# A change to a kernel

A Trainium2 kernel in Tile. Each change is traced through the code before it is run; then its result is given, and at the end why.

## The inputs

From the reference program:

~~~python
D_MODEL = 1024
BATCH = 1
SEQ = 512
DEPTH = 2
N_HEADS = 16
HEAD_DIM = D_MODEL // N_HEADS
D_FF = -(-8 * D_MODEL // (3 * 256)) * 256
N_A_LAYERS = DEPTH // 2
N_B_LAYERS = DEPTH - N_A_LAYERS
BLOCK = 128
ROPE_THETA = 10000.0
NORM_EPS = 1e-6
DILATED_BRANCHES = ((128, 1), (512, 4), (2048, 16))
N_A_LAYERS_2 = DEPTH // 2
N_B_LAYERS_2 = DEPTH - N_A_LAYERS_2
HG_HEADS = 8
HG_DIM = D_MODEL // HG_HEADS
HG_CHUNK = 32
SW_Q_HEADS = 16
SW_KV_HEADS = 4
SW_HEAD_DIM = D_MODEL // SW_Q_HEADS
SW_GROUP = SW_Q_HEADS // SW_KV_HEADS
SW_WINDOW = 128
REL_BUCKETS = 32
REL_MAX_DIST = 128
FFN_DIM = 2816
CONV_WIDTH = 3
ALPHA = (2.0 * DEPTH) ** 0.25
BETA = (8.0 * DEPTH) ** -0.25
LN_EPS = 1e-5
RMS_EPS = 1e-6
_drawn_inputs = setup_inputs
def setup_inputs(seed=0):
    out = dict(first_inputs(seed))
    for name, value in second_inputs(seed + 1).items():
        if name != "x":
            out[name + "_2"] = value
    return out
def setup_inputs(seed=0):
    import zlib
    import numpy as np
    out = dict(_drawn_inputs(seed))
    spreads = {}
    factors = {'norm_mix': 3.402,
     'norm_kv': 8.0,
     'norm_ffn': 3.038,
     'norm_final': 2.821,
     'hgrn_lb_logits_2': 4.947,
     'hgrn_gnorm_w_2': 29.438,
     'swa_sinks_2': 31.274,
     'rel_bias_2': 4.545,
     'ffn_conv_b_2': 8.0}
    for name, (base, spread) in spreads.items():
        noise = np.random.default_rng([zlib.crc32(name.encode()), seed]).standard_normal(out[name].shape)
        drawn = base * np.exp(spread * noise) if base else spread * noise
        out[name] = __import__('jax').numpy.asarray(drawn.astype(out[name].dtype))
    for name, factor in factors.items():
        out[name] = (out[name] * factor).astype(out[name].dtype)
    return out
~~~

## The kernel

This version passes the check below. Parts that the changes do not touch are left out, as marked.

~~~python
import math
from itertools import chain
import numpy as np
import concourse.bass as bass
from concourse import mybir
F32 = mybir.dt.float32
F32R = mybir.dt.float32r
I32 = mybir.dt.int32
U8 = mybir.dt.uint8
AF = mybir.ActivationFunctionType
ALU = mybir.AluOpType
PSUM = bass.MemoryType.PSUM
P = 128
S = 512
KT = 8
FT = 22
CHUNKS = ((0, 8), (8, 7), (15, 7))
ALPHA = 4.0 ** 0.25
LATE = 4
# ... lines 20 to 25 stand in the diff
def plan():
    out = []
    def cols(w, m, ks=range(KT), gain=None):
        out.append((w, [(k, m) for k in ks], gain))
    def rows(w, c, gain=None):
        for k0 in (0, 4):
            out.append((w, [(k, cc) for k in range(k0, k0 + 4) for cc in (c, c + 1)], gain))
    def late_out(w):
        for m in range(8):
            cols(w, m, range(LATE))
        for m0 in range(0, 8, LATE_M):
            out.append((w, [(k, m) for m in range(m0, m0 + LATE_M) for k in range(LATE, KT)], None))
    def gated(wa, ca, wb, cb, wd):
        for f0, nf in CHUNKS:
            for f in range(f0, f0 + nf):
                cols(wa, ca + f)
                cols(wb, cb + f)
            for m in range(8):
                cols(wd, m, range(f0, f0 + nf))
    for s in range(4):
        for c in (0, 1):
            cols("qkv", 2 * s + c)
        for c in (0, 1):
            cols("qkv", 8 + 2 * s + c)
        rows("qkv", 16 + 2 * s)
    late_out("o_a")
    gated("gate0", 0, "up0", 0, "down0")
# ... lines 53 to 59 stand in the diff
    gated("gate1", 0, "up1", 0, "down1")
    for g in range(5):
        if g:
            rows("hg_in", 14 + 2 * g)
            for c in (0, 1):
                cols("hg_in", 22 + 2 * g + c)
        if g < 4:
            for part in (0, 8):
                for c in (0, 1):
                    cols("hg_in", part + 2 * g + c)
    late_out("hg_out")
    gated("fi0", 0, "fi0", FT, "fo0")
    cols("skv", 0)
    rows("skv", 2)
    cols("skv", 1)
    for m in range(8):
        cols("swq", m)
# ... lines 77 to 134 left out
def _lay_out(x, norm_mix, w_qkv_a, w_o_a, norm_kv, w_kv, w_q_b, w_o_b, norm_ffn, w_gate, w_up, w_down,
# ... lines 136 to 138 left out
    mats = {
        "qkv": w_qkv_a[0], "o_a": w_o_a[0], "kv": w_kv, "q_b": w_q_b[0], "o_b": w_o_b[0],
# ... lines 141 to 148 left out
    for i, (name, tiles, _) in enumerate(blocks):
        m = mats[name]
        for t, (k, c) in enumerate(tiles):
            w[i, :, t * P:(t + 1) * P] = m[k * P:(k + 1) * P, c * P:(c + 1) * P]
    rows = {
# ... lines 154 to 157 left out
    for l in (0, 1):
        rows[f"ln_mix_g{l}"], rows[f"ln_mix_b{l}"] = ln_mix_g_2[l], ln_mix_b_2[l]
        rows[f"ln_ffn_g{l}"], rows[f"ln_ffn_b{l}"] = ln_ffn_g_2[l], ln_ffn_b_2[l]
        rows[f"cb{l}"] = ffn_conv_b_2[l]
        for t in range(3):
            rows[f"cw{l}{t}"] = ffn_conv_w_2[l, t]
    v = np.zeros((P, NVEC), np.float32)
    for n, (o, wd) in VOFF.items():
        v[:, o:o + wd] = rows[n].reshape(wd, P).T
    return {
        "xT": np.ascontiguousarray(x[0].T.reshape(KT, P, S).transpose(1, 0, 2)),
# ... lines 169 to 174 left out
    def next(self):
        self.i += 1
        return self.items[self.i % len(self.items)]
class Prog:
    def __init__(self, tc, A, out, stop=None):
        self.tc, self.nc, self.A, self.out, self.stop = tc, tc.nc, A, out, stop
    def defer(self, f):
        self.pend.append(f)
    def flush(self):
        pend, self.pend = self.pend, []
        for f in pend:
            f()
    def mm(self, out, l, r, start, stop=False):
        self.nc.tensor.matmul(out, lhsT=l, rhs=r, start=start, stop=True, skip_group_check=True)
    def warm(self, n):
        for _ in range(n):
            self.mm(self.bank[0][:, 0:P], self.ones, self.ones, True)
# ... lines 192 to 197 left out
    def w_dma(self, i):
        if i >= len(self.blocks):
            return
        nc, (name, tiles, gain) = self.nc, self.blocks[i]
        n = len(tiles) * P
        st = self.ring.tile([P, 1024], F32, name="wst", bufs=2)
        nc.sync.dma_start(out=st[:, 0:n], in_=self.A["w"][i, :, 0:n])
        if gain:
            k0 = tiles[0][0]
            nk = len(set(k for k, _ in tiles))
            g = self.vec(gain)[:, k0:k0 + nk]
            v = st[:, 0:n].rearrange("p (k c) -> p k c", k=nk)
            nc.gpsimd.tensor_tensor(out=v, in0=v, in1=g.unsqueeze(2).to_broadcast([P, nk, n // nk]), op=ALU.mult)
        self.staged[i] = st
    def w_room(self, pool, n):
        self.rooms.append((pool.tile([P, 1024], F32R, name=f"whi{n}", bufs=1), pool.tile([P, 1024], F32R, name=f"wlo{n}", bufs=1)))
    def w_hi(self):
# ... lines 215 to 218 left out
        while self.n_dma <= i:
# ... lines 220 to 222 left out
        self.split[i] = self.rooms.pop(0)
        self.nc.scalar.activation(out=self.split[i][0][:, 0:n], in_=self.staged[i][:, 0:n], func=AF.Copy)
    def w_lo(self, eng=None):
# ... lines 226 to 230 left out
        st, (hi, lo) = self.staged.pop(i), self.split[i]
        (eng or self.nc.vector).tensor_tensor(out=lo[:, 0:n], in0=st[:, 0:n], in1=hi[:, 0:n].bitcast(F32), op=ALU.subtract)
        while self.n_dma <= i + 2:
# ... lines 234 to 238 left out
        assert self.blocks[i][0] == name and i < self.n_lo, (i, self.blocks[i][0], name)
        return self.split[i]
    def w_free(self, n=1):
        for _ in range(n):
            self.rooms.append(self.split.pop(min(self.split)))
    def w_done(self, n, evac):
        self.w_free(n)
        for _ in range(n):
            self.w_hi()
        evac()
        for _ in range(n):
            self.w_lo()
    def mm3(self, out, lh, ll, rh, rl, start):
# ... lines 252 to 258 stand in the diff
            self.mm3(bank, hi[:, c], lo[:, c], rhs[0][:, k, :], rhs[1][:, k, :], t == 0)
# ... lines 260 to 266 stand in the diff
        for t, k in enumerate(ks):
            c = slice(t * P, (t + 1) * P)
            for (hi, lo), bank in zip(wa, banks):
                self.mm3(bank, hi[:, c], lo[:, c], rhs[0][:, k, :], rhs[1][:, k, :], t == 0)
            if mid and k == 6:
                mid()
        self.w_done(len(names), lambda: [evac(bank) for bank, evac in zip(banks, evacs)])
        yield
    def first_cols(self, names, rhs, banks, evacs, scaled=None, late=False):
        none = lambda bank: None
        yield from self.cols_n(names[:2], range(KT), rhs, banks[:2], (none, none))
        third = self.cols(names[2], range(KT), rhs, banks[2], none)
# ... lines 279 to 281 left out
        yield from third
# ... lines 283 to 285 left out
        for bank, evac in zip(banks, evacs):
            evac(bank)
        self.flush()
    def rows(self, name, lhs, banks, evac, grain=16):
        wb = [self.w_next(name), self.w_next(name)]
        for i in range(4):
            if i % 2 == 0:
                bank = banks.next()
            out = bank[:, 256 * (i % 2):256 * (i % 2) + 256]
            ts = slice(i * P, (i + 1) * P)
            for k in range(KT):
                hi, lo = wb[k // 4]
                c = slice((k % 4) * 256, (k % 4 + 1) * 256)
                xh, xl = lhs[0][:, k, ts], lhs[1][:, k, ts]
                self.mm(out, xh, hi[:, c], k == 0 and i % 2 == 0)
                self.mm(out, xl, hi[:, c], False)
                self.mm(out, xh, lo[:, c], False)
                if (k + 1) % grain == 0 and (i % 2 == 0 or k + 1 < KT):
                    yield
            if i % 2:
                ev = lambda: (evac(i - 1, bank[:, 0:256]), evac(i, bank[:, 256:512]))
                if i == 3:
                    self.w_done(2, ev)
                else:
                    ev()
                yield
    def half_unit(self, blk, rhs, bank, own=False):
        hi, lo = blk
        def f(k, cs):
            c = slice(k * P, (k + 1) * P)
# ... lines 316 to 318 left out
    def late_a(self, name, rhs, banks, evac, grain=4):
        for m in range(8):
            yield from self.cols(name, range(LATE), rhs, banks.next(), lambda b, m=m: evac(m, b), grain)
    def late_b(self, name, rhs, banks, evac, n=8 // LATE_M):
        for m0 in range(0, n * LATE_M, LATE_M):
            blk = self.w_next(name)
            for j in range(LATE_M):
                bank = banks.next()
                u = self.late_unit(blk, j, rhs, bank)
                for k in range(KT - LATE):
                    u(k, slice(0, S))
                if j == LATE_M - 1:
                    self.w_done(1, lambda: evac(m0 + j, bank))
                else:
                    evac(m0 + j, bank)
            yield
        self.flush()
    def late_ln(self, name, rhs, banks):
        def evac(m, bank):
            self.add_alpha(m, bank)
            self.ln_shift(m, banks)
        yield from self.late_a(name, rhs, banks, evac, 2 if name == "swo" else 4)
    def late_end(self, name, rhs, g, b):
        run(self.late_b(name, rhs, Ring(self.bank[0:6]), self.ln_add, 1))
        blks = [self.w_next(name) for _ in range(3)]
        units = [(LATE_M + LATE_M * i + j, KT - LATE, lambda bank, i=i, j=j: self.late_unit(blks[i], j, rhs, bank))
# ... lines 345 to 347 left out
    def late_unit(self, blk, j, rhs, bank):
        hi, lo = blk
        def f(k, cs):
            t = (KT - LATE) * j + k
            c = slice(t * P, (t + 1) * P)
            self.mm3(bank[:, 0:cs.stop - cs.start], hi[:, c], lo[:, c], rhs[0][:, LATE + k, cs], rhs[1][:, LATE + k, cs], k == 0)
        return f
    def weave(self, lin, n_lin, side, n_side, lead=0):
        done = 0
        for _ in range(lead):
            next(lin, None)
        for j in range(n_lin):
            next(lin, None)
            while done < n_side * (j + 1) // n_lin:
                next(side, None)
# ... lines 363 to 371 stand in the diff
        for h in (0, 1):
            own, oth = slice(64 * h, 64 * h + 64), slice(64 - 64 * h, 128 - 64 * h)
            nc.scalar.activation(out=t["sk"][h][own], in_=src[own], func=AF.Copy)
            self.defer(lambda h=h, own=own, oth=oth: nc.vector.tensor_tensor(
                out=t["sk"][h][oth], in0=src[own], in1=t["sk"][h][own].bitcast(F32), op=ALU.subtract))
    def pair_q(self, t, src):
        nc = self.nc
        for h in (0, 1):
            own, oth = slice(64 * h, 64 * h + 64), slice(64 - 64 * h, 128 - 64 * h)
            nc.scalar.activation(out=t["sq"][h][own], in_=src[own], func=AF.Copy)
            nc.vector.tensor_copy(out=t["sq"][h][oth], in_=src[own])
            self.defer(lambda h=h, own=own: nc.vector.tensor_tensor(
                out=t["ql"][own], in0=src[own], in1=t["sq"][h][own].bitcast(F32), op=ALU.subtract))
    def scores(self, out, t, h, lhs, ks, qs, start):
        own = slice(64 * h, 64 * h + 64)
        a = (t["sk"][h][:, ks], t["sq"][h][:, qs]), (t["sk"][h][own, ks], t["ql"][own, qs])
        for i, (k, q) in enumerate(a):
            self.mm(out, *((k, q) if lhs == "k" else (q, k)), start and i == 0)
    def split_act(self, dst, j, src, gain=None):
        nc = self.nc
        hi, lo = dst[0][:, j, :], dst[1][:, j, :]
        if gain is None:
            nc.scalar.activation(out=hi, in_=src, func=AF.Copy)
            self.defer(lambda: nc.vector.tensor_tensor(out=lo, in0=src, in1=hi.bitcast(F32), op=ALU.subtract))
        else:
            nc.scalar.activation(out=hi, in_=src, func=AF.Copy, scale=gain)
            self.defer(lambda: nc.vector.scalar_tensor_tensor(out=lo, in0=src, scalar=gain, in1=hi.bitcast(F32),
                                                              op0=ALU.mult, op1=ALU.subtract))
    def square_sum(self, m, src, eng):
# ... lines 401 to 403 left out
        else:
            sq = self.tmp.tile([P, S], F32, name="sq", bufs=3)
            nc.scalar.activation(out=sq, in_=src, func=AF.Square)
            self.defer(lambda: eng.tensor_tensor(out=self.acc, in0=self.acc, in1=sq, op=ALU.add))
    def rms_prep(self, m, gain):
        self.split_act(self.xn, m, self.x[:, m, :], self.vec(gain, m) if gain else None)
        self.square_sum(m, self.x[:, m, :], self.nc.gpsimd)
    def rsqrt(self, y, v, t):
# ... lines 412 to 414 left out
        yield
        for _ in range(3):
            ve.tensor_tensor(out=t, in0=y, in1=y, op=ALU.mult)
            yield
            ve.scalar_tensor_tensor(out=t, in0=t, scalar=-0.5, in1=v, op0=ALU.mult, op1=ALU.mult)
            yield
            ve.scalar_tensor_tensor(out=y, in0=t, scalar=1.5, in1=y, op0=ALU.add, op1=ALU.mult)
            yield
    def rms_stats(self):
        nc, bk, sm = self.nc, self.bank[7], self.small
        for i in range(4):
            self.mm(bk[:, 2 * i:2 * i + 2], self.acc[:, i * P:(i + 1) * P], self.ones[:, 0:2], i == 0)
        nc.vector.tensor_scalar(out=sm[:, 0:4], in0=bk[:, 0:8:2], scalar1=1.0 / 1024, scalar2=1e-6,
                                op0=ALU.mult, op1=ALU.add)
        run(self.rsqrt(self.r_tok, sm[:, 0:4], sm[:, 4:8]))
# ... lines 430 to 432 left out
    def rms_bcast(self):
        bk = self.bank[7]
        for i in range(4):
            self.mm(bk[:, i * P:(i + 1) * P], self.ones, self.dg[:, i, :], i == 0)
        self.nc.scalar.activation(out=self.r_bc, in_=bk, func=AF.Copy)
    def ln_shift(self, m, banks):
        nc = self.nc
        if m == 1:
            bk = banks.next()
            self.mm(bk, self.mean_w, self.x[:, 0, :], True)
            nc.scalar.activation(out=self.r_bc, in_=bk, func=AF.Copy)
        for j in {0: (), 1: (0, 1)}.get(m, (m,)):
            nc.gpsimd.tensor_tensor(out=self.x[:, j, :], in0=self.x[:, j, :], in1=self.r_bc, op=ALU.subtract)
    def ln_add(self, m, bank, cs=slice(0, S), direct=False):
        nc, x, n = self.nc, self.x[:, m, cs], cs.stop - cs.start
        nc.vector.tensor_tensor(out=x, in0=x, in1=bank[:, 0:n], op=ALU.add)
        self.flush()
        if direct:
            sq = self.tmp.tile([P, S], F32, name="sq", bufs=3)[:, 0:n]
            nc.scalar.activation(out=sq, in_=x, func=AF.Square)
            self.direct = (x, sq)
# ... lines 454 to 458 left out
        else:
            nc.gpsimd.tensor_tensor(out=acc1, in0=acc1, in1=x, op=ALU.add)
            sq = self.tmp.tile([P, S], F32, name="sq", bufs=3)[:, 0:n]
            nc.scalar.activation(out=sq, in_=x, func=AF.Square)
            self.defer(lambda: nc.vector.tensor_tensor(out=acc, in0=acc, in1=sq, op=ALU.add))
    def ln_stats(self, hf):
        nc, ve, bk = self.nc, self.nc.vector, self.bank[7]
        for i in (0, 1):
            ts, td = slice((2 * hf + i) * P, (2 * hf + i + 1) * P), slice(i * P, (i + 1) * P)
            for c, acc in ((0, self.acc1), (2, self.acc)):
                self.mm(bk[:, 4 * i + c:4 * i + c + 2], acc[:, ts], self.avg, i + c == 0)
                if self.direct:
                    self.mm(bk[:, 4 * i + c:4 * i + c + 2], self.direct[c // 2][:, td], self.avg, False)
# ... lines 472 to 475 left out
        yield
        ve.tensor_tensor(out=t, in0=m_, in1=m_, op=ALU.mult)
        yield
        ve.scalar_tensor_tensor(out=v, in0=ms, scalar=1e-5, in1=t, op0=ALU.add, op1=ALU.subtract)
        yield
        yield from self.rsqrt(r, v, t)
# ... lines 482 to 484 left out
        yield
        for i in (0, 1):
            ve.tensor_scalar(out=self.dg2[:, 2 * hf + i, :], in0=self.ident, scalar1=m_[:, i:i + 1], scalar2=None, op0=ALU.mult)
        yield
    def ln_bcast(self, hf):
        bk = self.bank[6 + hf]
        for a, d in ((0, self.dg), (256, self.dg2)):
            for i in (0, 1):
                self.mm(bk[:, a + i * P:a + (i + 1) * P], self.ones, d[:, 2 * hf + i, :], a + i == 0)
        cs = slice(256 * hf, 256 * hf + 256)
        self.nc.scalar.activation(out=self.acc[:, cs], in_=bk[:, 0:256], func=AF.Copy)
        self.nc.scalar.activation(out=self.r_bc[:, cs], in_=bk[:, 256:512], func=AF.Copy)
    def ln_apply(self, hf):
        nc, (g, b, split) = self.nc, self.ln_args
        cs = slice(256 * hf, 256 * hf + 256)
        ts = {}
        def scale(m):
# ... lines 502 to 560 left out
    def bridge(self, units, third, done, fill=()):
# ... lines 562 to 567 left out
        st = self.ln_stats(1)
# ... lines 569 to 580 left out
        for ks, us in ((range(1, 4), units[:2]), (range(4), units[2:]), (range(4, KT), units)):
            for k in ks:
# ... lines 583 to 593 left out
        run(rest)
        for k in range(KT):
# ... lines 596 to 600 left out
        for evac in done:
            self.w_hi()
            self.w_lo()
            evac()
    def ln_tail(self):
        rest, st = self.ln_rest, self.ln_stats(1)
        self.warm(6)
        for _ in range(3):
            next(rest)
        next(st)
        self.warm(14)
        for j, _ in enumerate(st):
# ... lines 613 to 615 left out
        run(rest)
        run(self.ln_apply(1))
    def add_res(self, m, bank):
        self.nc.vector.tensor_tensor(out=self.x[:, m, :], in0=self.x[:, m, :], in1=bank, op=ALU.add)
        self.flush()
    def add_alpha(self, m, bank):
        self.nc.vector.scalar_tensor_tensor(out=self.x[:, m, :], in0=self.x[:, m, :], scalar=ALPHA, in1=bank,
                                            op0=ALU.mult, op1=ALU.add)
        self.flush()
    def setup(self):
# ... lines 626 to 633 left out
        self.bank = [self.ps.tile([P, S], F32, name=f"bank{i}") for i in range(8)]
        self.vecs = f.tile([P, NVEC], F32, name="vecs")
        self.ident = f.tile([P, P], F32, name="ident")
        self.x = f.tile([P, KT, S], F32, name="x")
        self.xn = (f.tile([P, KT, S], F32R, name="xh"), f.tile([P, KT, S], F32R, name="xl"))
        nc.scalar.dma_start(out=self.vecs, in_=A["vecs"])
        nc.scalar.preload_act_table_set("natural_log_exp_and_others")
        for k in range(KT):
# ... lines 642 to 686 left out
    def rel_rows(self, heads):
        nc = self.nc
        for h in heads:
            bk = self.bank[3 + h % 2]
            self.mm(bk[:, 0:384], self.rel[:, h:h + 1].to_broadcast([33, P]), self.hot, True)
            r = self.tmp.tile([P, S], F32, name="sq", bufs=3)[:, 0:384]
            nc.scalar.activation(out=r, in_=bk[:, 0:384], func=AF.Copy)
            nc.sync.dma_start(out=self.A["rel_scratch"][h], in_=r)
    def stick(self):
        nc = self.nc
        lin, zr = Ring(self.bank[0:2] + self.bank[7:]), Ring(self.bank[2:6])
        with self.tc.tile_pool(name="stick", bufs=1) as pool:
            o = (pool.tile([P, KT, S], F32R, name="oh"), pool.tile([P, KT, S], F32R, name="ol"))
            identr, ntri = pool.tile([P, P], F32R, name="identr"), pool.tile([P, P], F32R, name="ntri")
            nones, causal = pool.tile([P, P], F32R, name="nones"), pool.tile([P, P], F32R, name="causal")
            consts = []
            for t, n in ((ntri, "ntri"), (causal, "causal")):
                e = pool.tile([P, S], F32, name="e", bufs=2)
                self.load_const(e[:, 0:P], n)
                consts.append((t, e[:, 0:P]))
            qk, vs = {}, {}
            def ev_q(s, c):
# ... lines 709 to 715 stand in the diff
                def f(bank):
                    t = self.tmp.tile([P, S], F32, name="sq", bufs=3)
                    nc.vector.tensor_tensor(out=t, in0=bank, in1=self.r_bc, op=ALU.mult)
                    self.pair_k(qk[2 * s + c], t)
                return f
            def ev_v(s):
                def f(i, bank):
                    nc.scalar.activation(out=vs[s][:, i, :], in_=bank, func=AF.Copy,
                                         scale=self.r_tok[:, i:i + 1])
                return f
            def group(s):
                vs[s] = pool.tile([P, 4, 256], F32, name="v", bufs=2)
                ev = [ev_q(s, 0), ev_q(s, 1), ev_k(s, 0), ev_k(s, 1)]
                if s == 0:
                    yield from self.first_cols(("qkv",) * 3, self.xn, self.bank[2:5], ev[:3], late=True)
                    nc.vector.tensor_copy(out=identr, in_=self.ident)
                    nc.vector.tensor_scalar(out=nones, in0=self.ones, scalar1=-1.0, scalar2=None, op0=ALU.mult)
# ... lines 733 to 740 stand in the diff
            UOFF, UW = (0, 384, 768), (384, 384, 512)
            JOFF = {2: 0, 3: 256, 1: 384, 0: 768}
            units = [(p, u) for p in range(8) for u in range(3)]
            st = {}
            def s1(p, u):
                if u == 0:
                    st[p] = [(pool.tile([P, 1280], F32R, name=f"sph{h}"), pool.tile([P, 1280], F32R, name=f"spl{h}"),
                              pool.tile([P, 1280], F32, name=f"w{h}")) for h in (0, 1)]
                banks = [zr.next(), zr.next()]
                st[p, u] = banks
                for n, (j, o0) in enumerate(UN[u]):
                    for h in (0, 1):
                        self.scores(banks[h][:, o0:o0 + S - P * j], qk[p], h, "k", slice(P * j, P * j + P), slice(P * j, S), n == 0)
                for n, (j, o0) in enumerate(UN[u]):
                    for h in (0, 1):
                        self.mm(banks[h][:, o0:o0 + P], identr, causal, False)
                W, off = UW[u], UOFF[u]
                es = st[p, u, "e"] = []
                for h in (0, 1):
                    e = pool.tile([P, S], F32, name="e", bufs=2)
                    nc.scalar.activation(out=e[:, 0:W], in_=banks[h][:, 0:W], func=AF.Abs)
                    nc.scalar.activation(out=e[:, 0:W], in_=e[:, 0:W], func=AF.Exp, scale=-1.0)
                    nc.scalar.activation(out=e[:, 0:W], in_=e[:, 0:W], func=AF.Ln, bias=1.0)
                    es.append(e)
            def s1b(p, u):
                W, off, banks = UW[u], UOFF[u], st[p, u]
                for h, e in enumerate(st.pop((p, u, "e"))):
                    sp = pool.tile([P, S], F32, name="sp", bufs=2)
                    nc.vector.scalar_tensor_tensor(out=sp[:, 0:W], in0=banks[h][:, 0:W], scalar=0.0, in1=e[:, 0:W],
                                                   op0=ALU.max, op1=ALU.add)
                    hi, lo, _ = st[p][h]
                    nc.vector.tensor_copy(out=hi[:, off:off + W], in_=sp[:, 0:W])
                    nc.vector.tensor_tensor(out=lo[:, off:off + W], in0=sp[:, 0:W], in1=hi[:, off:off + W].bitcast(F32),
                                            op=ALU.subtract)
            def s2(p, u):
                banks = st.pop((p, u))
                W, off = UW[u], UOFF[u]
                for h in (0, 1):
                    for j, o0 in UN[u]:
                        for part in (0, 1):
                            sp = st[p][h][part]
                            n = S - P * j
                            self.mm(banks[h][:, o0:o0 + n], ntri, sp[:, JOFF[j]:JOFF[j] + n], False)
                            for jj in range(j + 1, 4):
                                n = S - P * jj
                                b0 = o0 + P * (jj - j)
                                self.mm(banks[h][:, b0:b0 + n], nones, sp[:, JOFF[jj]:JOFF[jj] + n], False)
                for h in (0, 1):
                    nc.scalar.activation(out=st[p][h][2][:, off:off + W], in_=banks[h][:, 0:W], func=AF.Exp)
            def s3(p):
                v = vs[p // 2]
                ob = self.bank[6]
                for n, j in enumerate((0, 1, 2, 3)):
                    for h in (0, 1):
                        hv = (2 * (p % 2) + h) * 64
                        self.mm(ob[64 * h:64 * h + 64, P * j:S], v[:, j, hv:hv + 64],
                                st[p][h][2][:, JOFF[j]:JOFF[j] + S - P * j], n == 0)
                nc.scalar.activation(out=o[0][:, p, :], in_=ob, func=AF.Copy)
                nc.vector.tensor_tensor(out=o[1][:, p, :], in0=ob, in1=o[0][:, p, :].bitcast(F32), op=ALU.subtract)
# ... lines 800 to 807 left out
            def steps(a, b):
                for t in range(a, b):
                    step(t)
                    yield
            run(group(0))
            for s in range(1, 4):
                self.weave(chain(values(s - 1), group(s)), 12, steps(6 * s - 6, 6 * s), 6)
            self.weave(chain(values(3), self.late_a("o_a", o, lin, self.add_res)), 4 + LATE_N, steps(18, 26), 8)
            def fin(m, bank):
                self.add_res(m, bank)
                self.rms_prep(m, "norm_ffn0")
            run(self.late_b("o_a", o, Ring(self.bank[0:6]), fin))
    def swiglu(self, l, gain_next):
        nc = self.nc
        lin = Ring(self.bank[0:6])
        with self.tc.tile_pool(name="ffn", bufs=1) as pool:
            h = (pool.tile([P, 8, S], F32R, name="hh"), pool.tile([P, 8, S], F32R, name="hl"))
            hold = {}
            def ev_g(bank):
# ... lines 827 to 830 left out
                self.flush()
# ... lines 832 to 838 left out
            for ci, (f0, nf) in enumerate(CHUNKS):
                evs = [e for i in range(nf) for e in ((f"gate{l}", ev_g), (f"up{l}", ev_u(i)))]
                if ci == 0:
                    run(self.first_cols([n for n, _ in evs[:3]], self.xn, [lin.next() for _ in range(3)],
                                        [e for _, e in evs[:3]]))
                    evs = evs[3:]
                for n, e in evs:
                    run(self.cols(n, range(KT), self.xn, lin.next(), e))
                def ev(m):
                    def f(bank):
                        self.add_res(m, bank)
# ... lines 850 to 852 left out
                self.flush()
                d = f"down{l}"
                run(self.cols_n((d, d), range(nf), h, (lin.next(), lin.next()), (ev(0), ev(1))))
                for m in range(2, 8):
                    run(self.cols(d, range(nf), h, lin.next(), ev(m)))
                self.flush()
    def dilated(self):
        nc = self.nc
        lin, zr, tr = Ring(self.bank[0:2] + self.bank[7:]), Ring(self.bank[2:4]), Ring(self.bank[4:6])
        nc.scalar.preload_act_table_set("natural_log_exp_and_others")
        with self.tc.tile_pool(name="dil", bufs=1) as pool:
            o = (pool.tile([P, KT, S], F32R, name="oh"), pool.tile([P, KT, S], F32R, name="ol"))
            cosr = pool.tile([P, S], F32, name="cosr")
            sinr = pool.tile([P, S], F32, name="sinr")
# ... lines 867 to 916 stand in the diff
                    nc.vector.tensor_tensor_reduce(out=pr[h][:, 0:W], in0=banks[h][:, 0:W],
                                                   in1=lnc[:, 384 - P * i:S], scale=1.0, scalar=NEG,
                                                   op0=ALU.add, op1=ALU.max, accum_out=sm[:, h:h + 1])
                nc.vector.tensor_scalar(out=sm[:, 2:4], in0=sm[:, 0:2], scalar1=-1.0, scalar2=None, op0=ALU.mult)
                for h in (0, 1):
                    nc.scalar.activation(out=pr[h][:, 0:W], in_=pr[h][:, 0:W], func=AF.Exp, bias=sm[:, 2 + h:3 + h],
                                         accum_out=sm[:, 4 + h:5 + h])
                st[p, i] = (pr, sm, W)
            def dn(p, i):
                pr, sm, W = st[p, i]
                nc.vector.reciprocal(out=sm[:, 4:6], in_=sm[:, 4:6])
                for h in (0, 1):
                    nc.vector.tensor_scalar(out=pr[h][:, 0:W], in0=pr[h][:, 0:W], scalar1=sm[:, 4 + h:5 + h], scalar2=None,
                                            op0=ALU.mult)
            def d2(p, i):
                pr, _, _ = st.pop((p, i))
                for h in (0, 1):
# ... lines 934 to 948 stand in the diff
                        self.mm(ob[64 * h:64 * h + 64, P * j:S], v[:, j, hv:hv + 64],
                                st[p][h][:, WOFF[j]:WOFF[j] + S - P * j], j == 0)
                nc.scalar.activation(out=o[0][:, p, :], in_=ob, func=AF.Copy)
                nc.vector.tensor_tensor(out=o[1][:, p, :], in0=ob, in1=o[0][:, p, :].bitcast(F32), op=ALU.subtract)
            def steps(a, b):
                for t in range(a, b):
                    if LAG <= t < len(units) + LAG:
                        d2(*units[t - LAG])
                    if t < len(units):
                        d1(*units[t])
                    if 1 <= t <= len(units):
                        dn(*units[t - 1])
# ... lines 961 to 970 stand in the diff
            run(self.late_b("o_b", o, Ring(self.bank[0:6]), fin))
    def hgrn(self):
        nc = self.nc
        lin = Ring(self.bank[0:3])
        with self.tc.tile_pool(name="hgrn", bufs=1) as pool:
            o = (pool.tile([P, KT, S], F32R, name="oh"), pool.tile([P, KT, S], F32R, name="ol"))
            eye = pool.tile([P, P], U8, name="eye")
            lvl = pool.tile([P, 7, 64], U8, name="lvl")
            nc.vector.tensor_copy(out=eye, in_=self.ident)
            t = pool.tile([P, S], F32, name="a", bufs=2)
            self.load_const(t[:, 0:448], "lvl")
            nc.vector.tensor_copy(out=lvl.rearrange("p a b -> p (a b)"), in_=t[:, 0:448])
# ... lines 983 to 985 left out
            def ev_q(g, c):
                def f(bank):
                    self.flush()
# ... lines 989 to 994 left out
            def ev_f(g, c):
                hh = 2 * g + c
                def f(bank):
                    self.flush()
# ... lines 999 to 1009 left out
            def ev_v(g):
                def f(i, bank):
                    nc.scalar.activation(out=hd[g]["v"][:, i, :], in_=bank, func=AF.Copy,
                                         scale=self.r_tok[:, i:i + 1])
                return f
            def ev_g(g, c):
                def f(bank):
                    self.flush()
# ... lines 1018 to 1024 left out
            def group(g):
                hd[g] = {n: pool.tile([P, 2, S], F32, name="h" + n, bufs=2) for n in "qk"}
                hd[g]["t"] = pool.tile([P, 2, S], F32, name="ht", bufs=2)
                ev = [ev_q(g, 0), ev_q(g, 1), ev_f(g, 0), ev_f(g, 1)]
                if g == 0:
                    yield from self.first_cols(("hg_in",) * 3, self.xn, self.bank[2:5], ev[:3])
                    for m in range(KT):
                        nc.vector.scalar_tensor_tensor(out=self.x[:, m, :], in0=self.x[:, m, :],
                                                       scalar=self.vec("norm_final", m), in1=self.r_bc,
                                                       op0=ALU.mult, op1=ALU.mult)
                for e in ev[3 if g == 0 else 0:]:
                    yield from self.cols("hg_in", range(KT), self.xn, lin.next(), e)
            def rest(g):
                hd[g]["v"] = pool.tile([P, 4, 256], F32, name="hv", bufs=1)
                hd[g]["g"] = pool.tile([P, 2, S], F32, name="hg", bufs=1)
                yield from self.rows("hg_in", self.xn, lin, ev_v(g))
                for c in (0, 1):
                    yield from self.cols("hg_in", range(KT), self.xn, lin.next(), ev_g(g, c))
            def scan(g):
                self.flush()
# ... lines 1045 to 1050 left out
                for h in (0, 1):
                    bk = ring.next()
                    for i in range(4):
                        ts = slice(P * i, P * i + P)
                        self.mm(bk[:, ts], k[:, h, ts], q[:, h, ts], i == 0)
                    bks.append(bk)
# ... lines 1057 to 1060 left out
                yield
# ... lines 1062 to 1064 left out
                for l in range(9):
                    w = 1 << l
                    bk = ring.next()
                    self.flush()
                    if l < 7:
                        for h in (0, 1):
                            for i in range(4):
                                c0 = 256 * h + 64 * i
                                r = q[:, h, P * i:P * i + P].rearrange("p (b two w) -> p b two w", two=2, w=w)[:, :, 1, :]
                                self.mm(bk[:, c0:c0 + 64].rearrange("p (b w) -> p b w", w=w), k[:, h, P * i:P * i + P], r,
                                        h + i == 0)
                    elif l == 7:
                        for h in (0, 1):
                            for i in (0, 1):
                                c0 = 256 * h + P * i
                                self.mm(bk[:, c0:c0 + P], k[:, h, 256 * i:256 * i + P], q[:, h, 256 * i + P:256 * i + 256],
                                        h + i == 0)
                    else:
                        for h in (0, 1):
                            bk = ring.next()
                            for i in (0, 1):
                                self.mm(bk[:, 256 * i:256 * i + 256], k[:, h, P * i:P * i + P], q[:, h, 256:S], i == 0)
                            nc.scalar.activation(out=so2[:, h].rearrange("p b c -> p (b c)"), in_=bk, func=AF.Copy)
                    if l < 8:
                        qv = qf.rearrange("p (n two w) -> p n two w", two=2, w=w)
                        kv = kf.rearrange("p (n two w) -> p n two w", two=2, w=w)
                        tv = T.rearrange("p (n two) -> p n two", two=2)
                        n = 512 // w
                        nc.gpsimd.tensor_tensor(out=kv[:, :, 0, :], in0=kv[:, :, 0, :],
# ... lines 1094 to 1107 left out
                ob = [self.bank[6], self.bank[7]]
# ... lines 1109 to 1119 left out
                for h in (0, 1):
                    sq = self.tmp.tile([P, S], F32, name="sq", bufs=3)
# ... lines 1122 to 1148 left out
    def conv_ffn(self, l, last, fill=()):
        nc = self.nc
        lin = Ring(self.bank[0:6])
        with self.tc.tile_pool(name="cffn", bufs=1) as pool:
# ... lines 1153 to 1174 left out
            for ci, (f0, nf) in enumerate(CHUNKS):
                evs = [e for i in range(nf) for e in (ev_a(f0 + i), ev_b(f0 + i, i))]
                if ci == 0:
                    banks = [lin.next() for _ in range(3)]
# ... lines 1179 to 1184 left out
                def ev(m):
# ... lines 1186 to 1206 left out
    def window(self):
        nc = self.nc
        lin, zr, tr = Ring(self.bank[0:2]), Ring(self.bank[2:4] + [self.bank[5], self.bank[7]]), self.bank[4]
        with self.tc.tile_pool(name="win", bufs=1) as pool:
# ... lines 1211 to 1222 left out
            qs, st = {}, {}
# ... lines 1224 to 1230 left out
            def ev_v(i, bank):
                nc.scalar.activation(out=v[:, i, :], in_=bank, func=AF.Copy)
# ... lines 1233 to 1237 left out
            def d1(p, i):
                q, kv = qs[p], p // 2
                j0 = max(i - 1, 0)
                W = (i - j0 + 1) * P
                if i == 0:
                    st[p] = pool.tile([P, 2, 4, 256], F32, name="wT", bufs=2)
                banks = (zr.next(), zr.next())
                for h in (0, 1):
                    hs = slice(64 * h, 64 * h + 64)
# ... lines 1247 to 1249 left out
                for h in (0, 1):
                    sk = sink[:, 2 * p + h:2 * p + h + 1]
# ... lines 1252 to 1260 left out
            def dn(p, i):
                pr, sm, W = st[p, i]
# ... lines 1263 to 1266 left out
            def d2(p, i):
                pr, _, _ = st.pop((p, i))
                j0 = max(i - 1, 0)
                W = P * (i + 1 - j0)
# ... lines 1271 to 1273 left out
                dst = st[p].rearrange("p h j c -> p h (j c)")[:, :, 256 * i + P - W:256 * i + P]
# ... lines 1275 to 1279 left out
            def d3(p):
                ob, kv = self.bank[6], p // 2
# ... lines 1282 to 1289 left out
            def steps(a, b):
                for t in range(a, b):
                    if WLAG <= t < len(units) + WLAG:
                        d2(*units[t - WLAG])
                    if t < len(units):
                        d1(*units[t])
                    if 1 <= t <= len(units):
                        dn(*units[t - 1])
                    if t > WLAG and units[t - WLAG - 1][1] == 3:
                        d3(units[t - WLAG - 1][0])
                    yield
# ... lines 1301 to 1333 left out
                tc.tile_pool(name="tmp", bufs=2) as self.tmp, tc.tile_pool(name="ps", bufs=1, space=PSUM) as self.ps:
# ... lines 1335 to 1367 left out
def run(g):
    for _ in g:
        pass
# ... lines 1371 to 1385 left out
~~~

## The check

Each version is built for the chip and then run in the instruction-level simulator with its race detector on. The run must end, and the outputs must be finite and agree with the reference within bounds. A version can fail by a data race, a semaphore race, a deadlock, NaN or inf, wrong values, a read of memory that it has not written, or a refusal by the build. The simulator fills memory that was never written with NaN and refuses most reads of bytes that still belong to an earlier tile. Tile gives a tile its slot at its first write; tiles of one tag take their slots in the order in which the code first writes them, while other ready work may be reordered; a deadlock over slots is found when the kernel is built.

## Change 1, to the kernel above

~~~diff
--- before.py
+++ after.py
@@ -20,6 +20,9 @@
 LATE_M = 2
 LAG = 2
 WLAG = 3
+DUE = 2
+LEAD = 3
+RG = 4
 LATE_N = 8 * (1 + (LATE > 4))
 NEG = -1.0e30
 BIG = -(2.0 ** 100)
@@ -53,7 +56,6 @@
     for s in range(4):
         for c in (0, 1):
             cols("kv", 2 * s + c, gain="norm_kv")
-        for c in (0, 1):
             cols("q_b", 2 * s + c, gain="norm_mix1")
         rows("kv", 8 + 2 * s, gain="norm_kv")
     late_out("o_b")
@@ -252,7 +254,7 @@
         self.mm(out, lh, rh, start)
         self.mm(out, ll, rh, False)
         self.mm(out, lh, rl, False)
-    def cols(self, name, ks, rhs, bank, evac, grain=4):
+    def cols(self, name, ks, rhs, bank, evac, grain=4, then=None):
         hi, lo = self.w_next(name)
         for t, k in enumerate(ks):
             c = slice(t * P, (t + 1) * P)
@@ -260,7 +262,8 @@
             if (t + 1) % grain == 0 and t + 1 < len(ks):
                 yield
         self.w_done(1, lambda: evac(bank))
-        self.flush()
+        if then:
+            then()
         yield
     def cols_n(self, names, ks, rhs, banks, evacs, mid=None):
         wa = [self.w_next(n) for n in names]
@@ -363,9 +366,9 @@
                 done += 1
         run(lin)
         run(side)
-    def pair_tiles(self, pool, bufs):
-        t = {n: [pool.tile([P, S], F32R, name=f"{n}{h}", bufs=bufs) for h in (0, 1)] for n in ("sk", "sq")}
-        t["ql"] = pool.tile([P, S], F32R, name="ql", bufs=bufs)
+    def pair_tiles(self, make):
+        t = {n: [make(f"{n}{h}") for h in (0, 1)] for n in ("sk", "sq")}
+        t["ql"] = make("ql")
         return t
     def pair_k(self, t, src):
         nc = self.nc
@@ -709,7 +712,7 @@
                 def f(bank):
                     t = self.tmp.tile([P, S], F32, name="sq", bufs=3)
                     nc.vector.scalar_tensor_tensor(out=t, in0=bank, scalar=0.125, in1=self.r_bc, op0=ALU.mult, op1=ALU.mult)
-                    qk[2 * s + c] = self.pair_tiles(pool, 3)
+                    qk[2 * s + c] = self.pair_tiles(lambda n: pool.tile([P, S], F32R, name=n, bufs=3))
                     self.pair_q(qk[2 * s + c], t)
                 return f
             def ev_k(s, c):
@@ -733,8 +736,7 @@
                     for t, e in consts:
                         nc.vector.tensor_copy(out=t, in_=e)
                 for e in ev[3 if s == 0 else 0:]:
-                    yield from self.cols("qkv", range(KT), self.xn, lin.next(), e)
-                    self.flush()
+                    yield from self.cols("qkv", range(KT), self.xn, lin.next(), e, then=self.flush)
             def values(s):
                 yield from self.rows("qkv", self.xn, lin, ev_v(s), 8)
             UN = (((2, 0), (3, 256)), ((1, 0),), ((0, 0),))
@@ -867,50 +869,64 @@
             lnc = pool.tile([P, S], F32, name="lnc")
             for t, n in ((cosr, "cos"), (sinr, "sin"), (lnc, "lncount")):
                 self.load_const(t, n)
-            qkv, st = {}, {}
+            qk, vs, st, due = {}, {}, {}, []
             def scaled():
                 nc.vector.tensor_tensor(out=cosr, in0=cosr, in1=self.r_bc, op=ALU.mult)
                 nc.vector.tensor_tensor(out=sinr, in0=sinr, in1=self.r_bc, op=ALU.mult)
-            def ev_rope(dst, c, scale):
+            def tiles(p):
+                if p % 3 < 2:
+                    return self.pair_tiles(lambda n: pool.tile([P, S], F32R, name=n, bufs=2))
+                room = iter([o[i][:, m, :] for m in (7, 6, 5) for i in (0, 1)])
+                return self.pair_tiles(lambda n: next(room))
+            def tick(n=1):
+                self.flush()
+                for e in due:
+                    e[0] -= n
+                while due and due[0][0] <= 0:
+                    due.pop(0)[1]()
+            def ev_rope(p, part):
                 def f(bank):
-                    d = dst[:, c, :]
+                    scale = 0.125 if part else 1.0
+                    if not part:
+                        qk[p] = tiles(p)
                     t2 = pool.tile([P, S], F32, name="t2", bufs=2)
                     t3 = pool.tile([P, S], F32, name="t3", bufs=2)
+                    d = self.tmp.tile([P, S], F32, name="sq", bufs=3)
                     nc.vector.scalar_tensor_tensor(out=t2, in0=bank, scalar=scale, in1=sinr, op0=ALU.mult, op1=ALU.mult)
                     for a in range(0, P, 32):
                         nc.sync.dma_start(out=t3[a:a + 32, :], in_=t2[a ^ 32:(a ^ 32) + 32, :])
                     nc.vector.scalar_tensor_tensor(out=d, in0=bank, scalar=scale, in1=cosr, op0=ALU.mult, op1=ALU.mult)
                     nc.gpsimd.tensor_tensor(out=d, in0=d, in1=t3, op=ALU.add)
+                    due.append([DUE, lambda: (self.pair_q if part else self.pair_k)(qk[p], d)])
                 return f
             def ev_v(s):
                 def f(i, bank):
-                    nc.scalar.activation(out=qkv[s][2][:, i, :], in_=bank, func=AF.Copy,
+                    nc.scalar.activation(out=vs[s][:, i, :], in_=bank, func=AF.Copy,
                                          scale=self.r_tok[:, i:i + 1])
                 return f
             def group(s):
-                q = pool.tile([P, 2, S], F32, name="q", bufs=2)
-                k = pool.tile([P, 2, S], F32, name="k", bufs=2)
-                qkv[s] = (q, k, pool.tile([P, 4, 256], F32, name="v", bufs=2))
-                ev = [("kv", ev_rope(k, 0, 1.0)), ("kv", ev_rope(k, 1, 1.0)), ("q_b", ev_rope(q, 0, 0.125)),
-                      ("q_b", ev_rope(q, 1, 0.125))]
+                ev = [(n, ev_rope(2 * s + c, part)) for c in (0, 1) for part, n in enumerate(("kv", "q_b"))]
                 if s == 0:
                     yield from self.first_cols([n for n, _ in ev[:3]], self.xn, self.bank[2:5], [e for _, e in ev[:3]],
                                                scaled)
                 for n, e in ev[3 if s == 0 else 0:]:
                     yield from self.cols(n, range(KT), self.xn, lin.next(), e, 2)
             def values(s):
-                yield from self.rows("kv", self.xn, lin, ev_v(s))
+                vs[s] = pool.tile([P, 4, 256], F32, name="v", bufs=2)
+                yield from self.rows("kv", self.xn, lin, ev_v(s), RG)
+            def ticked(pieces):
+                for _ in pieces:
+                    tick()
+                    yield
             WOFF = (0, 512, 1024, 1536)
             units = [(p, i) for p in range(8) for i in range(4)]
             def d1(p, i):
-                q, k, _ = qkv[p // 2]
-                c, W = p % 2, P * (i + 1)
+                W = P * (i + 1)
                 if i == 0:
-                    st[p] = [pool.tile([P, 1920], F32, name=f"wT{h}", bufs=2) for h in (0, 1)]
+                    st[p] = [pool.tile([P, 1664], F32, name=f"wT{h}", bufs=2) for h in (0, 1)]
                 banks = (zr.next(), zr.next())
                 for h in (0, 1):
-                    hs = slice(64 * h, 64 * h + 64)
-                    self.mm(banks[h][:, 0:W], q[hs, c, P * i:P * i + P], k[hs, c, 0:W], True)
+                    self.scores(banks[h][:, 0:W], qk[p], h, "q", slice(0, W), slice(P * i, P * i + P), True)
                 sm = pool.tile([P, 6], F32, name="sm", bufs=3)
                 pr = [pool.tile([P, S], F32, name=f"pr{h}", bufs=LAG + 1) for h in (0, 1)]
                 for h in (0, 1):
@@ -934,15 +950,15 @@
                     bk = tr.next()
                     for j in range(i + 1):
                         nc.tensor.transpose(bk[:, P * j:P * j + P], pr[h][:, P * j:P * j + P], self.ident)
-                    dst = st[p][h].rearrange("p (j c) -> p j c", j=5)[:, 0:i + 1, P * i:P * i + P] if i < 3 else \
-                        st[p][h][:, P * i:P * i + 384 * 4].rearrange("p (j c) -> p j c", j=4)[:, :, 0:P]
+                    at = 256 if i == 3 else 0
+                    dst = st[p][h][:, P * i - at:P * i - at + 384 * (i + 1)].rearrange("p (j c) -> p j c", c=384)[:, :, at:at + P]
                     src = bk[:, 0:P * i + P].rearrange("p (j c) -> p j c", c=P)
                     if h:
                         nc.vector.tensor_copy(out=dst, in_=src)
                     else:
                         nc.scalar.activation(out=dst, in_=src, func=AF.Copy)
             def d3(p):
-                v, ob = qkv[p // 2][2], self.bank[6]
+                v, ob = vs[p // 2], self.bank[6]
                 for j in range(4):
                     for h in (0, 1):
                         hv = (2 * (p % 2) + h) * 64
@@ -961,10 +977,14 @@
                     if t > LAG and units[t - LAG - 1][1] == 3:
                         d3(units[t - LAG - 1][0])
                     yield
-            run(group(0))
+            run(ticked(group(0)))
+            tick(DUE)
+            self.flush()
             for s in range(1, 4):
-                self.weave(chain(values(s - 1), group(s)), 18 - 2 * (s == 1), steps(8 * s - 8, 8 * s), 8, 2 * (s == 1))
-            self.weave(chain(values(3), self.late_a("o_b", o, lin, self.add_res)), 2 + LATE_N, steps(24, 33 + LAG), 9 + LAG)
+                self.weave(ticked(chain(values(s - 1), group(s))), 24 - LEAD * (s == 1), steps(8 * s - 8, 8 * s), 8, LEAD * (s == 1))
+            tick(DUE)
+            self.flush()
+            self.weave(chain(values(3), self.late_a("o_b", o, lin, self.add_res)), 8 + LATE_N, steps(24, 33 + LAG), 9 + LAG)
             def fin(m, bank):
                 self.add_res(m, bank)
                 self.rms_prep(m, "norm_ffn1")
~~~

### Trace

1. Hunks in order.
- Constants `DUE = 2`, `LEAD = 3`, `RG = 4`.
- `plan`: block order per group becomes kv, q_b, kv, q_b.
- `cols`: the closing `self.flush()` goes; an optional `then` replaces it.
- `pair_tiles` takes a maker; `stick` passes one with `bufs=3`.
- `stick.group`: the flush moves ahead of the yield via `then=self.flush`.
- `dilated`: tags `q`, `k` go; pair tiles `sk0/1`, `sq0/1`, `ql` with `bufs=2`, or views of `o[i][:, 7/6/5, :]`; rope output `d` moves to `tmp` tag `sq` (`bufs=3`); a `due` queue; `v` allocated in `values`; `rows` with grain 4.
- `d1` uses `scores`; `wT` shrinks from 1920 to 1664; new `dst` in `d2`; new weave counts.

2. Does losing the flush in `cols` leave a deferred write unissued? In `swiglu`, `ev_g`, `add_res` and the line before `d = f"down{l}"` each flush. In `hgrn`, `ev_q`, `ev_f`, `ev_g` and `scan` open with `self.flush()`. `late_a` evacuates through `add_res` or `add_alpha`, which flush. In `stick`, `then=self.flush` issues at the same point as before. In `swiglu` a deferred low part of `h` is flushed by the next `ev_g`, one unit later. The bodies of `conv_ffn` and `window` that would decide are left out. For the final `down` evacuations, `rms_prep` defers accumulate until the next `add_res` flush. `square_sum` takes one `sq` tile per unit, so at most two are live of three.

3. Weight order. `ev` is `[(kv,2s),(q_b,2s),(kv,2s+1),(q_b,2s+1)]`, matching `plan`. The `w_next` assertion on names holds, and `values(s)` follows `group(s)` in both.

4. Group 0. `first_cols` evacuates K0, Q0, K1 back to back: three `d` tiles in `sq` slots, due = [2, 2, 2]. Its `self.flush()` issues nothing for them. The yields of `first_cols` all come before these evacuations as printed (lines 279 to 281 and 283 to 285 are left out). The fourth unit `cols(..., grain=2)` yields after t = 1, 3, 5: tick 1 gives [1,1,1], tick 2 pops `pair_k(0)`, `pair_q(0)`, `pair_k(1)`, tick 3 flushes their deferred subtractions, which are the last reads of the three `d`. Only then does the fourth evacuation allocate `d`. Every reader of the first slot is traced before the fourth write, so the slot frees. The final yield ticks Q1 to 1; `tick(DUE)` pops it and `self.flush()` finishes it.

5. Weave s = 1. Yields: `rows` with grain 4 gives 2 for i = 0 (k = 3, 7), 1 + 1 for i = 1, and the same for i = 2, 3, so 8. `group` gives 4 × 4 = 16. The total is 24, equal to 3 + 21. Side step n runs after j with 8(j+1)//21 > n: j+1 = 3, 6, 8, 11, 14, 16, 19, 21, so global yields 6, 9, 11, 14, 17, 19, 22, 24. K2 is evacuated before yield 12, popped at 13, flushed at 14. Q2 is popped at 17, flushed at 18. K3 is evacuated at 20, popped at 21. Q3 is evacuated at 24, with one count left.

6. Does pair 3 overwrite pair 0 too early? Pooled pairs are 0, 1, 3, 4, 6, 7, so 3 takes the slot of 0. The last reader of pair 0 is `d1(0,3)` at step 3, yield 14, before the write at 21.

7. Weave s = 2, 3 (24 yields, steps after 3, 6, ..., 24). Q3 pops at yield 1 and flushes at 2; `d1(3,0)` is step 12, at yield 15. For s = 2, K4 pops at 13 and Q4 at 17 into the slot of pair 1, whose last reader is step 7 of the previous weave. Pair 5 writes the `o` rooms: K5 at yield 21, while `d1(2,3)` is step 11 at yield 12. For s = 3, K6 at yield 13 takes the slot of 3, read last at step 15; K7 at 21 takes the slot of 4, read last at step 19, yield 12. `d1(2,0)` at step 8 and `d1(4,0)`, `d1(6,0)` find both K and Q flushed in the prior weave. Q7 is closed by `tick(DUE)` and `self.flush()`.

8. Do the borrowed `o` rows collide with results? The five rooms are `o[0][7]`, `o[1][7]`, `o[0][6]`, `o[1][6]`, `o[0][5]`. `d3(p)` runs at t − 3 = 4p + 3, so `d3(5)` at t = 26, `d3(6)` at 30, `d3(7)` at 34, the last step of `steps(24, 35)`. The last read of pair 5 is `d1(5,3)` at t = 23. `late_a` reads only k in 0..3, written by t = 18. `late_b` reads 4..7 after the weave. The rooms are F32R views of F32R tiles, the same dtype as the pooled ones. `LATE_N` = 8, while `late_a` with grain 4 over 4 tiles yields once per m, giving 8; the total of 16 agrees.

9. `v` timing. `d3(0)` at t = 6 (yield 22) follows `values(0)` ending at yield 8. `d3(1)` at t = 10 reads `vs[0]` in weave 2 while `values(1)` fills slot two. `values(2)` in weave 3 reuses slot one, whose readers ended at t = 10. `d3(3)` at t = 18 reads `vs[1]`; `values(3)` comes later. `d3(6)` at t = 30 runs after j+1 = 11, past the 8 yields of `values(3)`.

10. Scores. `lhs="q"` gives lhsT `sq[h][:, qs]` and rhs `sk[h][:, 0:W]`. `sq` holds the high part in both halves and `sk` holds high and low, giving qh·kh + qh·kl; the second matmul adds ql·kh over `own`. Only the first has `start`, and each h has its own bank. For h = 1 the pair both write one bank, the second from rows 64–127. The Trainium skill, PSUM page, warns about row tiles of one tiling mode in one bank; the first matmul spans all 128 rows, so these are not two such row tiles. In `pair_k` the two SBUF inputs `src[own]` and `sk[h][own]` start in the same quadrant.

11. `dst` indices. Block j of query tile i must land at `WOFF[j] + P*(i-j)` = 512j + 128i − 128j = 384j + 128i. For i < 3 the slice starts at 128i, with offset 384j; the end for i = 2 is 256 + 1152 = 1408. For i = 3 it starts at 128, ends at 128 + 1536 = 1664, and the position is 128 + 384j + 256 = 384 + 384j, as needed. `d3` reads up to 1536 + 128 = 1664. Every column read for j is written by i ≥ j.

12. Space. Removed: `q`, `k` at 4 KiB × 2 × 2 = 16 KiB, and `wT` 1 KiB × 4 = 4 KiB. Added: 5 × 2 KiB × 2 = 20 KiB. The net change is zero.

13. Weighing. No fault follows from the printed lines. The riskiest new access is the fourth `d` in the three `sq` slots, closed by the flush in `tick` at the third inner yield; next is pair 5 in `o`, closed by `d3(5)` running at t = 26. The open item is the dropped flush in unprinted evacuations of `conv_ffn` and `window`. The forecast is a pass.

Verdict before the run: it passes the check (chance of passing: 72 in 100).

### Result

The version passed the check.

## Why change 1 passed

A near version read memory that it had not written, or went out of bounds:

~~~text
RuntimeError: Attempt to read data for sbuf tensor ql_6323 (id: 591) accessed memory that's potentially conflicting with
  - ql_5668 (line 878, 
~~~

From that version to this one:

~~~diff
--- before.py
+++ after.py
@@ -980,7 +980,9 @@
             run(ticked(group(0)))
             tick(DUE)
+            self.flush()
             for s in range(1, 4):
                 self.weave(ticked(chain(values(s - 1), group(s))), 24 - LEAD * (s == 1), steps(8 * s - 8, 8 * s), 8, LEAD * (s == 1))
             tick(DUE)
+            self.flush()
             self.weave(chain(values(3), self.late_a("o_b", o, lin, self.add_res)), 8 + LATE_N, steps(24, 33 + LAG), 9 + LAG)
             def fin(m, bank):
~~~

The weak point is `ql` of pair 7. The rule comes from the code: `tick` calls `self.flush()` before it pops `due`, and `pair_q` writes `t["ql"]` only through `self.defer`. So `tick(DUE)` leaves that subtraction pending.

The last weave is not `ticked`, and the printed `rows`, `w_done` and `ev_v` do not flush. Without the second added flush, the next printed one is in `add_res`, in piece 9, after the 8 yields of `values(3)`. That weave spreads 11 steps over 16 pieces. `d1(7, 0)` is t = 28, the fifth step, and 11 × 8 // 16 = 5, so it is issued after piece 8. Its `scores` reads `t["ql"][own, qs]` one piece before the write.

Pooled pairs 0, 1, 3, 4, 6, 7 share two `ql` slots. In the message `ql_6323` is therefore likely pair 7 and `ql_5668` likely pair 4, the earlier owner of those bytes. The message names the tiles, not the pairs.

The `self.flush()` after the second `tick(DUE)` issues the write before t = 24. The first added flush looks redundant: the next weave's first `tick` flushes at yield 1, and `d1(1, 0)` comes at yield 17. Removing only that one is not run. The simulator pass settles nothing about the chip.

The trace in hindsight. The forecast was right. Step 7 decided it: "Q7 is closed by `tick(DUE)` and `self.flush()`". It did not count how narrow that is: `d1(7, 0)` comes after piece 8 and the next printed flush in piece 9. Step 13 left this access out of its ranking.

Step 2 rested on left-out bodies (`conv_ffn`, `window`, the up evacuation in `swiglu`), and step 4 on left-out lines of `first_cols`; the pass settles both for the simulator. Step 10's reading of the row-tile warning for two matmuls in one bank stays open for the chip: not run.

To carry over. When a change queues a producer that itself defers a write, check whether the drain flushes before or after it pops. Then, wherever the ticking wrapper stops, count pieces from the last pop to the next flush and compare with the piece that issues the first reader.
